# A change to a kernel

A Trainium2 kernel in raw Bass. Each change is traced through the code before it is run; then its result is given, and at the end why.

## The inputs

From the reference program:

~~~python
D_MODEL = 1024
BATCH = 1
SEQ = 2048
DEPTH = 1
CHUNK = 64
MIX_WIDTH = D_MODEL
ATTN_WIDTH = MIX_WIDTH // 2
SGU_WIDTH = MIX_WIDTH - ATTN_WIDTH
HEAD_DIM = 64
N_HEADS = ATTN_WIDTH // HEAD_DIM
KV_HEADS = 2
GQA_GROUP = N_HEADS // KV_HEADS
WINDOW = 128
WINDOW_CHUNKS = WINDOW // CHUNK
ROPE_THETA = 10000.0
SGU_BLOCK = 128
SGU_GROUPS = 4
SGU_GROUP_DIM = SGU_WIDTH // SGU_GROUPS
Q_DIM = N_HEADS * HEAD_DIM
KV_DIM = KV_HEADS * HEAD_DIM
IN_DIM = Q_DIM + 2 * KV_DIM + 2 * SGU_WIDTH
D_FF = int(math.ceil((8 * D_MODEL / 3) / 256) * 256)
NORM_EPS = 1e-6
NEG_INF = -1e30
kernel_name = "hymba_swa_sink_gmlp_sandwich_block"
_drawn_inputs = setup_inputs
def setup_inputs(seed: int = 0) -> dict:
    key = jax.random.key(seed)
    ks = jax.random.split(key, 18)
    f32 = jnp.float32
    def gain(k, n):
        return 1.0 + 0.05 * jax.random.normal(k, (DEPTH, n), f32)
    return {
        "x": jax.random.normal(ks[0], (BATCH, SEQ, D_MODEL), f32),
        "norm_mix_pre": gain(ks[1], D_MODEL),
        "norm_mix_post": gain(ks[2], D_MODEL),
        "w_in": jax.random.normal(ks[3], (DEPTH, D_MODEL, IN_DIM), f32) * D_MODEL ** -0.5,
        "attn_sinks": 0.5 * jax.random.normal(ks[4], (DEPTH, N_HEADS), f32),
        "sgu_ln_g": gain(ks[5], SGU_WIDTH),
        "sgu_ln_b": 0.02 * jax.random.normal(ks[6], (DEPTH, SGU_WIDTH), f32),
        "sgu_w": jax.random.normal(ks[7], (DEPTH, SGU_GROUPS, SGU_BLOCK, SGU_BLOCK), f32) * SGU_BLOCK ** -0.5,
        "sgu_b": 1.0 + 0.1 * jax.random.normal(ks[8], (DEPTH, SGU_GROUPS, SGU_BLOCK), f32),
        "norm_out_attn": gain(ks[9], ATTN_WIDTH),
        "norm_out_sgu": gain(ks[10], SGU_WIDTH),
        "w_out": jax.random.normal(ks[11], (DEPTH, MIX_WIDTH, D_MODEL), f32) * MIX_WIDTH ** -0.5,
        "norm_ffn_pre": gain(ks[12], D_MODEL),
        "norm_ffn_post": gain(ks[13], D_MODEL),
        "w_gate": jax.random.normal(ks[14], (DEPTH, D_MODEL, D_FF), f32) * D_MODEL ** -0.5,
        "w_up": jax.random.normal(ks[15], (DEPTH, D_MODEL, D_FF), f32) * D_MODEL ** -0.5,
        "w_down": jax.random.normal(ks[16], (DEPTH, D_FF, D_MODEL), f32) * D_FF ** -0.5,
    }
def setup_inputs(seed=0):
    import zlib
    import numpy as np
    out = dict(_drawn_inputs(seed))
    spreads = {}
    factors = {'attn_sinks': 8.0, 'sgu_ln_g': 3.015, 'sgu_ln_b': 7.019}
    for name, (base, spread) in spreads.items():
        noise = np.random.default_rng([zlib.crc32(name.encode()), seed]).standard_normal(out[name].shape)
        drawn = base * np.exp(spread * noise) if base else spread * noise
        out[name] = __import__('jax').numpy.asarray(drawn.astype(out[name].dtype))
    for name, factor in factors.items():
        out[name] = (out[name] * factor).astype(out[name].dtype)
    return out
~~~

## The kernel

This version passes the check below. Parts that the changes do not touch are left out, as marked.

~~~python
import numpy as np
import concourse.bass as bass
from concourse import mybir
F32 = mybir.dt.float32
F32R = mybir.dt.float32r
BF16 = mybir.dt.bfloat16
ALU = mybir.AluOpType
ACT = mybir.ActivationFunctionType
AX_X = mybir.AxisListType.X
P = 128
SEQ, D = 2048, 1024
KD = D // P
TILES = SEQ // P
HD, NH, KVH = 64, 8, 2
PAIRS = NH // KVH
AW = NH * HD
SW = 512
SG = SW // P
CH = 64
QKV = AW + 2 * KVH * HD
WIN = QKV + 2 * SW
DFF = 2816
BLK = 1024
NB = SEQ // BLK
BT = BLK // P
BP = BT // 2
GW = 256
NG = DFF // GW
GROUPS = NB * NG
HK = KD // 2
Q = HK * P
ZQ = QKV // 2
NP = TILES // 2
NQ = NP - 1
A11, A12, A22, L1, L2, L3, L4 = range(7)
B12, B22, B11, B21, R3, R1, R2, R4 = range(8)
UP_PRODUCTS = [(A11, B11), (L1, R1), (L2, R2), (L3, R3), (A12, B21), (L4, B22), (A22, R4)]
DOWN_PRODUCTS = [A11, L2, L3, A22, L1, L4, A12]
EPS = 1e-6
NEG = -1e30
def build_kernel(nc, x, x_q, w_uv, w_qkv, w_out, w_gu, w_dn, gain_in, gain_out, post_mix, pre_ffn,
                 post_ffn, sinks, ln_g, ln_b, sgu_wt, sgu_bt, rope, out):
    mix_d = nc.dram_tensor("mix_d", (SEQ, D), F32).ap()
    hl_d = nc.dram_tensor("hl_d", (NP, P, 2, 7, Q), F32).ap()
    x1_d = nc.dram_tensor("x1_d", (SEQ, D), F32).ap()
    h2_d = nc.dram_tensor("h2_d", (NB, P, BP, 7, Q), F32).ap()
    act_d = nc.dram_tensor("act_d", (NB, P, 7, BP, NG, P), F32).ap()
    KB = 1024
    START = 1152
    def at(name, kb, shape, dt=F32):
        return nc.alloc_sbuf_tensor_at(name, [P] + list(shape), dt, offset=START + int(kb * KB))
    w_at = [168 - 16 * i for i in range(7)]
    wu_raw = [at(f"wu_raw{i}", kb + 8, [HK, SW]) for i, kb in enumerate(w_at)]
    wu_lo = [at(f"wu_lo{i}", kb + 8, [HK, SW], F32R) for i, kb in enumerate(w_at)]
    wu_hi = [at(f"wu_hi{i}", kb, [HK, SW], F32R) for i, kb in enumerate(w_at)]
    lb_raw = [at(f"lb_raw{i}", 30 * i, [8, Q]) for i in range(2)]
    lb_lo = [at(f"lb_lo{i}", 30 * i, [8, Q], F32R) for i in range(2)]
    lb_hi = [at(f"lb_hi{i}", 30 * i + 16, [7, Q], F32R) for i in range(2)]
    xs = [at(f"xs{i}", 60 + 4 * i, [D]) for i in range(2)]
    lng, lnb = at("lng", 68, [SW]), at("lnb", 70, [SW])
    bp1, bp5, bu2, bu3 = (at(n, 184 + 2 * i, [SW]) for i, n in enumerate(("bp1", "bp5", "bu2", "bu3")))
    bv12, bv21, bv22 = (at(n, 192 + 2 * i, [SW]) for i, n in enumerate(("bv12", "bv21", "bv22")))
    gu = [at(f"gu{i}", 198 + 2 * i, [SW]) for i in range(2)]
    tn = [at(f"tn{i}", 202 + 2 * i, [SW]) for i in range(2)]
    vn = [at(f"vn{i}", 206 + 2 * i, [SW]) for i in range(2)]
# ... lines 66 to 72 stand in the diff
    wq_in = {q: at(f"wq_in{q}", kb, [HK, ZQ]) for q, kb in ((B22, 8), (B21, 0), (B12, 60), (B11, 22))}
    wq_r1, wq_r2 = at("wq_r1", 16, [HK, ZQ]), at("wq_r2", 22, [HK, ZQ])
    xa_raw = [at(f"xa_raw{i}", w_at[5 + i] + 12, [2, Q]) for i in range(2)]
    aO = at("aO", 0, [AW])
    cs = at("cs", 60, [TILES, 96])
    mixA = [at(f"mixA{i}", 66 + 2 * i, [AW]) for i in range(2)]
    squaresA = at("squaresA", 70, [AW], BF16)
    ap1, ap5, au2, au3 = (at(n, 184 + 1.5 * i, [ZQ]) for i, n in enumerate(("ap1", "ap5", "au2", "au3")))
    ropeA, ropeB = at("ropeA", 190, [AW + P]), at("ropeB", 192.5, [AW + P])
    krot = at("krot", 195, [P])
    z = [at(f"z{i}", 196 + 3 * i, [QKV]) for i in range(2)]
    qrot, qT = at("qrot", 202, [AW]), at("qT", 204, [AW])
    kA = [at(f"kA{i}", 206 + 0.5 * i, [P]) for i in range(2)]
    kB = at("kB", 207, [P])
    vA = [at(f"vA{i}", 207.5 + 0.5 * i, [P]) for i in range(3)]
    vB = [at(f"vB{i}", 209 + 0.5 * i, [P]) for i in range(2)]
    probs = at("probs", 210, [NH * P])
    probsT = at("probsT", 214, [NH * P])
    raw_at = [116, 116, 116, 100, 84, 116, 100, 84]
    wo_hi_at = [180, 148, 168, 176, 156, 136, 144, 124]
    wo_lo_at = [164, 132, 172, 152, 160, 140, 120, 128]
    wout_raw = [at(f"wout_raw{c}", kb, [D]) for c, kb in enumerate(raw_at)]
    wout_hi = [at(f"wout_hi{c}", kb, [D], F32R) for c, kb in enumerate(wo_hi_at)]
    wout_lo = [at(f"wout_lo{c}", kb, [D], F32R) for c, kb in enumerate(wo_lo_at)]
    mixT_hi = [at(f"mixT_hi{i}", 32 + 4 * i, [D], F32R) for i in range(2)]
    mixT_lo = [at(f"mixT_lo{i}", 40 + 4 * i, [D], F32R) for i in range(2)]
    mixin = [at(f"mixin{i}", 48 + 4 * i, [D]) for i in range(2)]
    xres = [at(f"xres{i}", 56 + 4 * i, [D]) for i in range(2)]
    ytmp = at("ytmp", 112, [D])
    quarters = at("quarters", 202, [8, Q])
    postm = at("postm", 188, [D])
    pref = at("pref", 184, [D])
    h2n = at("h2n", 116, [D])
    squares2 = at("squares2", 200, [D], BF16)
    s_at = [0, 16, 64, 168, 152, 120, 136]
    s_raw = [at(f"s_raw{i}", kb + 8, [BP, Q]) for i, kb in enumerate(s_at)]
    s_hi = [at(f"s_hi{i}", kb, [BP, Q], F32R) for i, kb in enumerate(s_at)]
    s_lo = [at(f"s_lo{i}", kb + 8, [BP, Q], F32R) for i, kb in enumerate(s_at)]
    t_at = [80, 32]
    t_raw = [at(f"t_raw{u}", kb, [8, Q]) for u, kb in enumerate(t_at)]
    t_lo = [at(f"t_lo{u}", kb, [8, Q], F32R) for u, kb in enumerate(t_at)]
    t_hi = [at(f"t_hi{u}", kb + 16, [7, Q], F32R) for u, kb in enumerate(t_at)]
    th = [at(f"th{i}", 184 + 2 * i, [512]) for i in range(2)]
    v12, v21, u2, u3, p1, p5, v22 = (at(n, 188 + 2 * i, [512]) for i, n in enumerate(("v12", "v21", "u2", "u3", "p1", "p5", "v22")))
    ac = at("ac", 202, [8, 512])
    sil = at("sil", 110, [4, 512])
    tb_hi_at, tb_lo_at = [0, 22], [80, 44]
    tb_raw = [at(f"tb_raw{i}", kb, [NG, 512]) for i, kb in enumerate(tb_lo_at)]
    tb_sub = [at(f"tb_sub{i}", kb, [NG, 512]) for i, kb in enumerate(tb_hi_at)]
    tb_hi = [at(f"tb_hi{i}", kb, [NG, 512], F32R) for i, kb in enumerate(tb_hi_at)]
    tb_lo = [at(f"tb_lo{i}", kb, [NG, 512], F32R) for i, kb in enumerate(tb_lo_at)]
    sb_raw = [at(f"sb_raw{i}", kb, [NG, P]) for i, kb in enumerate((102, 130))]
    sb_hi = [at(f"sb_hi{i}", kb, [NG, P], F32R) for i, kb in enumerate((66, 119))]
    sb_lo = [at(f"sb_lo{i}", kb + 5.5, [NG, P], F32R) for i, kb in enumerate((66, 119))]
    y = at("y", 144, [TILES, D])
    postf = at("postf", 208, [D])
    squares3 = at("squares3", 212, [D], BF16)
    x1r = [at(f"x1r{i}", 110 + 4 * i, [D]) for i in range(2)]
    place = [218.0]
    def small(name, *shape):
        t = at(name, place[0], shape)
        place[0] += (4 * int(np.prod(shape)) + 31) // 32 * 32 / KB
        return t
    ident = small("ident", P)
# ... lines 137 to 174 left out
    w_sum, w_hi_done, w_split = sem("w_sum"), sem("w_hi_done"), sem("w_split")
# ... lines 176 to 209 left out
    tb_in, tb_sub_in = [sem(f"tb_in{i}") for i in range(4)], pair("tb_sub_in")
    tb_sum, tb_hi_done, tb_split = sem("tb_sum"), sem("tb_hi_done"), sem("tb_split")
    sb_in = pair("sb_in")
    sb_hi_done, sb_split = sem("sb_hi_done"), sem("sb_split")
    dn_done, y_added = sem("dn_done"), sem("y_added")
    ssf_done, msf_ready, rstdf_ready = sem("ssf_done"), sem("msf_ready"), sem("rstdf_ready")
    ssl_done, tail_done = sem("ssl_done"), sem("tail_done")
    yf_done, out_done, x1r_in, out_stored = sem("yf_done"), sem("out_done"), pair("x1r_in"), sem("out_stored")
    def rows(t):
        return bass.ds(t * P, P)
    def flat(ap):
        return ap.rearrange("p a n -> p (a n)")
    def chunk(c):
        return slice(c * P, (c + 1) * P)
    def final_tile(f):
        return 2 * f + 1 if f < TILES // 2 else 2 * f - TILES
    def add_x1(e, f):
        t = final_tile(f)
        e.wait_ge(x1r_in[f % 2], 16 * (f // 2 + 1))
        e.wait_ge(yf_done, f + 1)
        e.tensor_tensor(y[:, t, :], y[:, t, :], x1r[f % 2][:, :], ALU.add).then_inc(out_done, 1)
    def over_groups(e, body):
        for b in range(NB):
            body(b * NG, b, True, False)
            with e.Fori(1, NG - 1) as g:
                body(b * NG + g, b, False, False)
            body(b * NG + NG - 1, b, False, True)
    block = nc.Block()
    with block:
        @block.sync
        def _(e):
            e.dma_start(gq[:, :], gain_in).then_inc(gains_in, 16)
            def load_xq(j):
                if j >= 2:
                    e.wait_ge(in_done, 7 * (j - 1))
                if j >= 3:
                    e.wait_ge(hl_out, 64 * (j - 2))
                e.dma_start(lb_raw[j % 2][:, 0:4, :], x_q[NP - 1 - j, :, :, :]).then_inc(xq_in[j % 2], 16)
            def load_xs(j):
                for par in range(2):
                    if j:
                        e.wait_ge(ssx_done, 2 * j)
                    e.dma_start(xs[par][:, :], x[rows(2 * (NP - 1 - j) + par), :]).then_inc(xs_in[par], 16)
            def store_hl(j, c):
                first, end = ((1, 4), (4, 8))[c]
                e.wait_ge(lsplit, 3 * j + (1, 3)[c])
                e.dma_start(hl_d[NP - 1 - j, :, 0, first - 1:end - 1, :],
                            lb_hi[j % 2][:, first - 1:end - 1, :].bitcast(F32)).then_inc(hl_out, 16)
                e.dma_start(hl_d[NP - 1 - j, :, 1, first - 1:end - 1, :],
                            lb_lo[j % 2][:, first:end, :].bitcast(F32)).then_inc(hl_out, 16)
            def store_mixB(j):
                for i, par in enumerate((1, 0)):
                    e.wait_ge(mix_done, 2 * j + i + 1)
                    e.dma_start(mix_d[rows(2 * (NP - 1 - j) + par), AW:D], sB[par][:, :]).then_inc(mixB_out[par], 16)
            e.dma_start(lb_raw[0][:, 0:2, :], x_q[NP - 1, :, 0:2, :]).then_inc(xq_half, 16)
            e.dma_start(wu_b11[:, 0:2, :], w_uv[2, :, 0:2, :]).then_inc(w_in_loaded[B11], 16)
            e.dma_start(wu_b11[:, 2:4, :], w_uv[2, :, 2:4, :]).then_inc(b11_rest, 16)
            e.dma_start(lb_raw[0][:, 2:4, :], x_q[NP - 1, :, 2:4, :]).then_inc(xq_in[0], 16)
            e.dma_start(wu_b12[:, 0:2, :], w_uv[0, :, 0:2, :]).then_inc(w_in_loaded[B12], 16)
            e.dma_start(wu_b12[:, 2:4, :], w_uv[0, :, 2:4, :]).then_inc(b12_rest, 16)
            for dst, q in ((wu_b22, B22), (wu_b21, B21)):
                e.dma_start(dst[:, :, :], w_uv[q, :, :, :]).then_inc(w_in_loaded[q], 16)
            load_xq(1)
            load_xs(0)
# ... lines 274 to 281 stand in the diff
            load_xs(3)
            for j in range(2, NP - 1):
                load_xq(j + 1)
                if j == 2:
                    store_hl(j, 0)
                    store_hl(j, 1)
                store_mixB(j - 2)
                if j + 2 < NP:
                    load_xs(j + 2)
                if j > 2:
                    store_hl(j, 0)
                    store_hl(j, 1)
            def load_wq(q):
                e.dma_start(wq_in[q][:, :, :], w_qkv[q, :, :, :]).then_inc(w_in_loaded[q], 16)
            e.wait_ge(ssx_done, TILES)
            load_wq(B12)
            e.wait_ge(in_done, 7 * (NP - 2) + 4)
            e.wait_ge(hl_out, 64 * (NP - 2))
            load_wq(B11)
            load_wq(B22)
            e.wait_ge(in_done, 7 * (NP - 2) + 5)
            load_wq(B21)
            store_mixB(NP - 3)
            def load_hl_hi(p):
                b = (p + 1) % 2
                e.dma_start(lb_hi[b][:, :, :].bitcast(F32), hl_d[p, :, 0, :, :]).then_inc(hl_in[b], 16)
            def load_hl_lo(p):
                b = (p + 1) % 2
                e.dma_start(lb_lo[b][:, 1:8, :].bitcast(F32), hl_d[p, :, 1, :, :]).then_inc(hl_in[b], 16)
            def store_mixA(k):
                e.wait_ge(mix_done, TILES + k + 1)
                e.dma_start(mix_d[rows(k), 0:AW], mixA[k % 2][:, :]).then_inc(mixA_out[k % 2], 16)
            def load_mix(k):
                if k < 2:
                    e.wait_ge(in_done, 7 * (2 * NP - 1))
                else:
                    e.wait_ge(mixT_full, 2 * k - 2)
                e.wait_ge(mixA_out[k % 2], 16 * (k // 2 + 1))
                e.wait_ge(mixB_out[k % 2], 16 * NP)
                e.dma_start(mixin[k % 2][:, :], mix_d[rows(k), :]).then_inc(mix_in[k % 2], 16)
            def load_x(k):
                e.dma_start(xres[k % 2][:, :], x[rows(k), :]).then_inc(xres_in[k % 2], 16)
            def load_wout(c):
                if c >= 5:
                    e.wait_ge(wout_split, c - 2)
                elif c in (1, 2):
                    e.wait_ge(wout_split, c)
                e.dma_start(wout_raw[c][:, :], w_out[chunk(c), :]).then_inc(wout_in[c], 16)
            e.wait_ge(w_sum, 4 + 3)
            e.dma_start(cs[:, :, :], rope).then_inc(cs_in, 16)
            e.wait_ge(w_sum, 4 + 4)
            e.wait_ge(w_split, 9 + 3)
            load_hl_hi(1)
            store_mixB(NP - 2)
            e.wait_ge(w_sum, 4 + 4)
            e.wait_ge(w_split, 9 + 6)
            load_hl_lo(1)
            store_mixB(NP - 1)
            for j in range(NP - 1):
                if j + 2 < NP - 1:
                    e.wait_ge(in_done, 7 * (NP + j + 1))
                    load_hl_hi(j + 2)
                    load_hl_lo(j + 2)
                if j == 3:
# ... lines 346 to 510 left out
            for c, half in enumerate((slice(512, D), slice(0, 512))):
# ... lines 512 to 592 left out
                if j:
                    rms_A(2 * j - 1)
                if j + 1 < NP:
                    lower_right(j + 1)
                    rotate(2 * j + 2)
                else:
                    rms_mix(0)
                rms_A(2 * j)
            rms_y(0)
            rms_A(TILES - 1)
            for k in range(1, TILES):
                rms_mix(k)
                rms_y(k)
            e.wait_ge(ssy_done, TILES)
            for f in range(TILES):
                e.wait_ge(msf_ready, f + 1)
                if f >= 2:
                    e.wait_ge(yf_done, f - 1)
                e.tensor_tensor(rstdf[:, f % 2:f % 2 + 1], msf[:, f % 2:f % 2 + 1], mhalf[:, 0:1],
                                ALU.pow).then_inc(rstdf_ready, 1)
                if f < TILES - 1:
                    add_x1(e, f)
        @block.scalar
        def _(e):
            def first_hi(h):
                e.wait_ge((xq_half, xq_in[0])[h], 16)
                quads = slice(2 * h, 2 * h + 2)
                for k in range(HK):
                    ins = e.activation(lb_hi[0][:, quads, chunk(k)], lb_raw[0][:, quads, chunk(k)], ACT.Copy,
                                       scale=gq[:, 8 * h + k:8 * h + k + 1])
                ins.then_inc(lhi_done, 2 - h)
            def scale_xq(j):
                q = lb_raw[j % 2]
                e.wait_ge(xq_in[j % 2], 16 * (j // 2) + 16)
                for kh in range(2):
                    for k in range(HK):
                        quads = q[:, 2 * kh:2 * kh + 2, k * P:(k + 1) * P]
                        ins = e.activation(quads, quads, ACT.Copy, scale=gq[:, 8 * kh + k:8 * kh + k + 1])
                ins.then_inc(xq_scaled, 1)
            def left_hi(j, c):
                b = j % 2
                first, end = ((1, 4), (4, 6), (6, 8))[c]
                if c:
                    e.wait_ge(lsum_done, 4 * (j - 1) + 2 * c)
                else:
                    e.wait_ge(xq_scaled, j)
                if 2 <= j < NP:
                    e.wait_ge(in_done, 7 * (j - 1))
                    if j >= 3:
                        e.wait_ge(hl_out, 64 * (j - 2))
                e.activation(lb_hi[b][:, first - 1:end - 1, :], lb_raw[b][:, first:end, :], ACT.Copy).then_inc(lhi_done, 1)
            def wu_hi_part(slot, src, ks=slice(0, HK)):
                e.activation(wu_hi[slot][:, ks, :], src[:, ks, :], ACT.Copy).then_inc(w_hi_done, 1)
            def stats_x(j):
                if j:
                    e.wait_ge(rstdx_ready, j)
                for par in range(2):
                    e.wait_ge(xs_in[par], 16 * (j + 1))
                    e.activation(squaresx[par][:, :], xs[par][:, :], ACT.Square,
                                 accum_out=ssx[:, par:par + 1]).then_inc(ssx_done, 1)
                e.wait_ge(ssx_done, 2 * j + 2)
                e.activation(msx[:, :], ssx[:, :], ACT.Copy, scale=1.0 / D, bias=EPS).then_inc(msx_ready, 1)
            def uv_copy(j, c):
                e.wait_ge(in_done, 7 * j + c + 1)
# ... lines 657 to 663 stand in the diff
                if j and par:
                    e.wait_ge(rsmix_ready, j)
                e.activation(squaresB[par][:, :], sB[par][:, :], ACT.Square, accum_out=ssB[:, par:par + 1]).then_inc(ssmix_done, 1)
            def mean_B(j):
                e.wait_ge(ssmix_done, 2 * j + 2)
                e.activation(msB[:, :], ssB[:, :], ACT.Copy, scale=1.0 / SW, bias=EPS).then_inc(msmix_ready, 1)
            def mix_B(j):
                e.wait_ge(rsmix_ready, j + 1)
                for par in (1, 0):
                    e.activation(sB[par][:, :], sB[par][:, :], ACT.Copy, scale=rsB[:, par:par + 1]).then_inc(mix_done, 1)
            def gelu_v(j, par):
                r = rstdx[:, 2 * (NP - 1 - j) + par:2 * (NP - 1 - j) + par + 1]
                dst = (bv12, bv22)[par]
                if par:
                    e.wait_ge(rstdx_ready, j + 1)
                if j:
                    e.wait_ge((v12_first, v22_first)[par], j)
                    e.activation(dst[:, :], dst[:, :], ACT.Gelu, scale=r).then_inc(gel_done, 1)
# ... lines 682 to 688 stand in the diff
                if j == 0:
                    e.wait_ge(in_done, 6 + par)
                    src = GU[0][3 * par]
                elif par:
                    e.wait_ge(v21_first, j)
                    src = bv21[:, :]
                else:
                    e.wait_ge(in_done, 7 * j + 5)
                    src = GU[j % 2][0]
                if j:
                    e.wait_ge(sB_done, 2 * j)
                e.activation(gu[par][:, :], src, ACT.Gelu, scale=r).then_inc(gel_done, 1)
            def wq_hi_part(i):
                e.wait_ge(in_done, 7 * (NP - 1) + i + 1)
                t = UP_PRODUCTS[i][1]
                if t < R3:
                    src = wq_in[t]
                    e.wait_ge(w_in_loaded[t], 32 if t != B11 else 32)
                else:
                    src = {R1: wq_r1, R2: wq_r2}[t] if t in (R1, R2) else wq_raw[i]
                    e.wait_ge(w_sum, 4 + {R1: 1, R2: 2, R3: 3, R4: 4}[t])
                e.activation(wq_hi[i][:, :, :], src[:, :, :], ACT.Copy).then_inc(w_hi_done, 1)
            e.wait_ge(gains_in, 16)
            first_hi(0)
            e.wait_ge(w_in_loaded[B11], 16)
            wu_hi_part(0, wu_b11, slice(0, 2))
            e.wait_ge(b11_rest, 16)
            wu_hi_part(0, wu_b11, slice(2, 4))
            first_hi(1)
            e.wait_ge(w_in_loaded[B12], 16)
            e.activation(wu_hi[6][:, 0:2, :], wu_b12[:, 0:2, :], ACT.Copy).then_inc(b12_hi, 1)
            e.wait_ge(b12_rest, 16)
            wu_hi_part(6, wu_b12, slice(2, 4))
            e.wait_ge(w_in_loaded[B22], 16)
            wu_hi_part(5, wu_b22)
            e.wait_ge(w_in_loaded[B21], 16)
            wu_hi_part(4, wu_b21)
            scale_xq(1)
            e.wait_ge(w_sum, 1)
            wu_hi_part(1, wu_raw[1])
# ... lines 729 to 743 stand in the diff
            gelu_u(0, 1)
            uv_copy(1, 1)
            scale_xq(2)
            left_hi(2, 0)
            gelu_v(1, 1)
            stats_x(2)
            left_hi(2, 1)
            left_hi(2, 2)
            gelu_u(1, 0)
            gelu_v(1, 0)
            gelu_u(1, 1)
            squares_B(0, 1)
            squares_B(0, 0)
            mean_B(0)
            for j in range(2, NP):
                ahead = j + 1 < NP
                if j == 2:
                    mix_B(0)
                uv_copy(j, 0)
                if j == 2:
                    scale_xq(j + 1)
                elif ahead:
                    stats_x(j + 1)
                else:
                    wq_hi_part(0)
                uv_copy(j, 1)
                if ahead:
                    if j > 2:
                        scale_xq(j + 1)
                    left_hi(j + 1, 0)
                    if j == 2:
                        stats_x(j + 1)
                else:
                    wq_hi_part(1)
                    wq_hi_part(2)
                squares_B(j - 1, 1)
                gelu_v(j, 1)
                if ahead:
                    left_hi(j + 1, 1)
                else:
                    wq_hi_part(3)
                gelu_u(j, 0)
                squares_B(j - 1, 0)
                mean_B(j - 1)
                if ahead:
                    left_hi(j + 1, 2)
                else:
                    wq_hi_part(4)
                mix_B(j - 1)
                gelu_v(j, 0)
                if not ahead:
                    wq_hi_part(5)
                gelu_u(j, 1)
            def qkv_copy(p, c):
                e.wait_ge(in_done, 7 * (NP + p) + c + 1)
                e.wait_ge((u2_first, v22_first)[c], NQ + p)
                e.activation((ap1, ap5)[c][:, :], QB[c], ACT.Copy).then_inc(in_copied, 1)
            def upper_left(p):
                e.wait_ge(in_done, 7 * (NP + p) + 5)
                if p:
                    e.wait_ge(rope_mul, 6 * p - 3)
                else:
                    e.wait_ge(sB_done, TILES)
                e.activation(z[0][:, 0:ZQ], QB[0], ACT.Copy).then_inc(z11_done, 1)
# ... lines 808 to 853 left out
            def again_hi(c):
# ... lines 855 to 859 left out
                else:
                    left_hi(NP, c)
# ... lines 862 to 1088 left out
        def _(e):
            def first_lo(h):
                e.wait_ge(lhi_done, 2 + h)
                quads = slice(2 * h, 2 * h + 2)
                for k in range(HK):
# ... lines 1094 to 1111 left out
                e.wait_ge(lhi_done, 3 * j + c + 1)
                e.tensor_tensor(lb_lo[b][:, first:end, :], lb_raw[b][:, first:end, :],
                                lb_hi[b][:, first - 1:end - 1, :].bitcast(F32), ALU.subtract).then_inc(lsplit, 1)
            def wu_lo_part(slot, src, done, ks=slice(0, HK)):
                e.wait_ge(w_hi_done, done)
                e.tensor_tensor(wu_lo[slot][:, ks, :], src[:, ks, :], wu_hi[slot][:, ks, :].bitcast(F32),
                                ALU.subtract).then_inc(w_split, 1)
            def wu_sum(i):
                if i == 1:
                    e.wait_ge(b11_rest, 16)
                    for ks in (slice(0, 2), slice(2, 4)):
                        e.wait_ge(w_in_loaded[B12] if ks.start == 0 else b12_rest, 16)
                        ins = e.tensor_tensor(wu_raw[1][:, ks, :], wu_b12[:, ks, :], wu_b11[:, ks, :], ALU.subtract)
                        if ks.start == 0:
                            wu_lo_part(5, wu_b22, 4)
                    ins.then_inc(w_sum, 1)
                if i == 2:
                    e.wait_ge(w_in_loaded[B22], 16)
                    e.wait_ge(w_sum, 1)
                    e.tensor_tensor(wu_raw[2][:, :, :], wu_b22[:, :, :], wu_raw[1][:, :, :],
                                    ALU.subtract).then_inc(w_sum, 1)
                if i == 3:
                    e.tensor_tensor(wu_raw[3][:, :, :], wu_b22[:, :, :], wu_b12[:, :, :], ALU.subtract).then_inc(w_sum, 1)
                if i == 6:
                    e.wait_ge(w_in_loaded[B21], 16)
                    e.wait_ge(w_sum, 2)
                    e.wait_ge(in_done, 3)
                    e.tensor_tensor(wu_raw[6][:, :, :], wu_b21[:, :, :], wu_raw[2][:, :, :],
                                    ALU.subtract).then_inc(w_sum, 1)
            def gate(j, par):
                n = 2 * j + 1 - par
                bank = GU[j % 2][2 + par]
                e.wait_ge(g_full, n + 1)
                e.wait_ge(gel_done, 4 * j + (2, 4)[par])
                if j:
                    e.wait_ge(mixB_out[par], 16 * j)
                for g in range(SG):
                    ins = e.scalar_tensor_tensor(out=sB[par][:, chunk(g)], in0=bank[:, chunk(g)], scalar=sgub[:, g:g + 1],
                                                 in1=gu[par][:, chunk(g)], op0=ALU.add, op1=ALU.mult)
                ins.then_inc(sB_done, 1)
            def norm_stats(j, par):
                n = 2 * j + 1 - par
                src = (bv12, bv22)[par]
                e.wait_ge(gel_done, 4 * j + (3, 1)[par])
                e.bn_stats(st6[:, par, :], src[:, :]).then_inc(norm_step, 1)
                e.wait_ge(norm_step, 4 * n + 1)
                e.bn_aggr(mv[:, par, :], st6[:, par, :]).then_inc(norm_step, 1)
                e.wait_ge(norm_step, 4 * n + 2)
                e.tensor_scalar(varm[:, par:par + 1], mv[:, par, 1:2], EPS, None, ALU.add).then_inc(norm_step, 1)
                if n == 0:
                    e.wait_ge(consts, 16 * 6)
                e.scalar_tensor_tensor(out=tn[par][:, :], in0=src[:, :], scalar=mv[:, par, 0:1], in1=lng[:, :],
                                       op0=ALU.subtract, op1=ALU.mult).then_inc(norm_step, 1)
            def normed(j, par):
                n = 2 * j + 1 - par
                e.wait_ge(rstdv_ready, n + 1)
                e.wait_ge(norm_step, 4 * n + 4)
                if j:
                    e.wait_ge(g_full, n - 1)
                else:
                    e.wait_ge(w_sum, 4)
                e.scalar_tensor_tensor(out=vn[par][:, :], in0=tn[par][:, :], scalar=rstdv[:, par:par + 1], in1=lnb[:, :],
                                       op0=ALU.mult, op1=ALU.add).then_inc(vn_ready, 1)
            def uv_u2(j):
# ... lines 1176 to 1182 stand in the diff
                e.wait_ge(u2_first, j)
                if j > 1:
                    e.wait_ge(v22_first, j - 1)
                e.tensor_tensor(bu3[:, :], GU[j % 2][3], bu2[:, :], ALU.add).then_inc(u3_first, 1)
            def uv_corner(j):
                e.wait_ge(in_copied, 2 * j)
                e.wait_ge(u3_first, j)
                e.wait_ge(norm_step, 4 * (2 * j - 1))
                e.tensor_tensor(bv22[:, :], bu3[:, :], bp5[:, :], ALU.add).then_inc(v22_first, 1)
            def uv_upper(j):
                e.wait_ge(in_done, 7 * j + 6)
                e.wait_ge(norm_step, 8 * j)
                e.tensor_tensor(bv12[:, :], GU[j % 2][1], bu2[:, :], ALU.add).then_inc(v12_first, 1)
            def uv_lower(j):
                e.wait_ge(in_done, 7 * j + 7)
                e.wait_ge(gel_done, 4 * j)
                e.tensor_tensor(bv21[:, :], GU[j % 2][3], bu2[:, :], ALU.add).then_inc(v21_first, 1)
            def wq_sum(t):
                if t == R1:
                    e.wait_ge(in_done, 7 * (NP - 1))
                    e.wait_ge(w_in_loaded[B12], 32)
                    e.wait_ge(w_in_loaded[B11], 32)
                    e.tensor_tensor(wq_r1[:, :, :], wq_in[B12][:, :, :], wq_in[B11][:, :, :],
                                    ALU.subtract).then_inc(w_sum, 1)
                if t == R2:
                    e.wait_ge(w_in_loaded[B22], 32)
                    e.wait_ge(w_split, 9 + 1)
                    e.wait_ge(w_sum, 4 + 1)
                    e.tensor_tensor(wq_r2[:, :, :], wq_in[B22][:, :, :], wq_r1[:, :, :],
                                    ALU.subtract).then_inc(w_sum, 1)
                if t == R3:
                    e.wait_ge(in_done, 7 * (NP - 1) + 4)
                    e.tensor_tensor(wq_raw[3][:, :, :], wq_in[B22][:, :, :], wq_in[B12][:, :, :],
                                    ALU.subtract).then_inc(w_sum, 1)
                if t == R4:
                    e.wait_ge(in_done, 7 * NP)
                    e.wait_ge(w_in_loaded[B21], 32)
                    e.wait_ge(w_sum, 4 + 2)
                    e.tensor_tensor(wq_raw[6][:, :, :], wq_in[B21][:, :, :], wq_r2[:, :, :],
                                    ALU.subtract).then_inc(w_sum, 1)
            def wq_lo_part(i):
                t = UP_PRODUCTS[i][1]
                src = wq_in[t] if t < R3 else {R1: wq_r1, R2: wq_r2}[t] if t in (R1, R2) else wq_raw[i]
                e.wait_ge(w_hi_done, 9 + i + 1)
                e.tensor_tensor(wq_lo[i][:, :, :], src[:, :, :], wq_hi[i][:, :, :].bitcast(F32), ALU.subtract).then_inc(w_split, 1)
            e.wait_ge(gains_in, 16)
            first_lo(0)
            wu_lo_part(0, wu_b11, 1, slice(0, 2))
            wu_lo_part(0, wu_b11, 2, slice(2, 4))
            first_lo(1)
            e.wait_ge(b12_hi, 1)
            e.tensor_tensor(wu_lo[6][:, 0:2, :], wu_b12[:, 0:2, :], wu_hi[6][:, 0:2, :].bitcast(F32),
                            ALU.subtract).then_inc(b12_split, 1)
            wu_lo_part(6, wu_b12, 3, slice(2, 4))
            wu_sum(1)
            wu_lo_part(4, wu_b21, 5)
            wu_sum(2)
            left_sums(1)
# ... lines 1241 to 1252 stand in the diff
            normed(0, 1)
            uv_corner(1)
            norm_stats(0, 0)
            left_sums(2)
            normed(0, 0)
            left_lo(2, 0)
            norm_stats(1, 1)
            uv_upper(1)
            left_lo(2, 1)
            gate(0, 1)
            gate(0, 0)
            uv_lower(1)
            left_lo(2, 2)
            normed(1, 1)
            norm_stats(1, 0)
            normed(1, 0)
            for j in range(2, NP):
                ahead = j + 1 < NP
                if not ahead:
                    wq_sum(R1)
                    wq_lo_part(0)
                    wq_sum(R2)
                uv_u2(j)
                gate(j - 1, 1)
                if ahead:
                    left_sums(j + 1)
                uv_u3(j)
                uv_corner(j)
                if ahead:
                    left_lo(j + 1, 0)
                else:
                    wq_lo_part(1)
                    wq_sum(R3)
                gate(j - 1, 0)
                if ahead:
                    norm_stats(j, 1)
                    left_lo(j + 1, 1)
                    uv_upper(j)
                    left_lo(j + 1, 2)
                    normed(j, 1)
                    norm_stats(j, 0)
                    uv_lower(j)
                    normed(j, 0)
                else:
                    uv_upper(j)
                    norm_stats(j, 1)
                    wq_lo_part(2)
                    normed(j, 1)
                    uv_lower(j)
                    wq_sum(R4)
                    wq_lo_part(3)
                    norm_stats(j, 0)
                    wq_lo_part(4)
                    normed(j, 0)
            def qkv_u2(p):
                e.wait_ge(in_done, 7 * (NP + p) + 3)
                e.wait_ge(in_copied, 2 * (NQ + p) + 1)
                e.tensor_tensor(au2[:, :], QB[2], ap1[:, :], ALU.add).then_inc(u2_first, 1)
            def qkv_u3(p):
                e.wait_ge(in_done, 7 * (NP + p) + 4)
                e.wait_ge(u2_first, NQ + p + 1)
                if p:
                    e.wait_ge(v22_first, NQ + p)
# ... lines 1316 to 1564 left out
            def t_lo_parts(n, u):
                e.wait_ge(tsum_done, 4 * n + 4)
                for c, (first, end) in enumerate(((1, 4), (4, 6), (6, 8))):
# ... lines 1568 to 1786 left out
            for c, half in enumerate((slice(512, D), slice(0, 512))):
# ... lines 1788 to 1791 left out
        def _(e):
# ... lines 1793 to 1799 left out
            def uv_first():
# ... lines 1801 to 1803 left out
                for left, bank in first:
                    for k in range(HK):
# ... lines 1806 to 1810 left out
                for left, bank in first:
                    for k in range(HK):
# ... lines 1813 to 1819 left out
                for slot, split, lefts, banks in ((6, 3, (1, 0), (c12, c22)), (5, 4, (2, 3), (c12, c22)),
# ... lines 1821 to 1823 left out
                    for left, bank in zip(lefts, banks):
                        for k in range(HK):
# ... lines 1826 to 1832 left out
                            ins = e.matmul(bank, lo, wu_hi[slot][:, k, :], start=False, stop=slot < 6 and k == HK - 1,
                                           skip_group_check=True)
                        ins.then_inc(in_done, 1)
            def uv_product(j, i):
# ... lines 1837 to 1857 left out
                for k in range(HK):
# ... lines 1859 to 1862 left out
                    ins = e.matmul(bank, lo, wu_hi[i][:, k, :], start=False, stop=k == HK - 1, skip_group_check=True)
# ... lines 1864 to 1891 left out
            def qkv_product(p, i, ks=range(HK)):
# ... lines 1893 to 1914 left out
                for k in ks:
# ... lines 1916 to 1919 left out
                    ins = e.matmul(bank, lo, wq_hi[i][:, k, :], start=False, stop=k == HK - 1, skip_group_check=True)
                if ks[-1] == HK - 1:
# ... lines 1922 to 1933 left out
            def scores(k):
# ... lines 1935 to 1942 left out
                for i in range(PAIRS):
                    for half, window in enumerate((kA[k % 2], kB)):
# ... lines 1945 to 1956 left out
            def weighted(k):
# ... lines 1958 to 1965 left out
                for h in range(NH):
                    kv = h // PAIRS
                    for half, vals in enumerate((vA[k % 3], vB[k % 2])):
# ... lines 1969 to 2071 left out
            def up_half(n, g, u, first, begin):
                for i, (s, t) in enumerate(UP_PRODUCTS):
# ... lines 2074 to 2095 left out
                    for k in range(HK):
# ... lines 2097 to 2100 left out
                        ins = e.matmul(bank, lo, s_hi[i][:, :, w], start=False, stop=k == HK - 1, skip_group_check=True)
# ... lines 2102 to 2135 left out
def kernel(x, norm_mix_pre, norm_mix_post, w_in, attn_sinks, sgu_ln_g, sgu_ln_b, sgu_w, sgu_b,
# ... lines 2137 to 2141 left out
    def halves(w, n):
        w = w.reshape(2, HK, P, 2, n).transpose(0, 3, 2, 1, 4)
        return np.stack([w[0, 1], w[1, 1], w[0, 0], w[1, 0]])
    def quads(w):
        w = np.asarray(w)[0].reshape(2, HK, P, NG, 2, P).transpose(3, 2, 0, 4, 1, 5)
# ... lines 2147 to 2149 left out
    arrays = {
        "x": np.asarray(x)[0],
        "x_q": np.asarray(x)[0].reshape(NP, 2, P, 2, HK, P).transpose(0, 5, 1, 3, 4, 2)
        .reshape(NP, P, 4, Q)[:, :, [2, 0, 1, 3]],
        "w_uv": halves(np.asarray(w_in)[0][:, QKV:], SW), "w_qkv": halves(np.asarray(w_in)[0][:, :QKV], ZQ),
# ... lines 2155 to 2171 left out
~~~

## The check

Each version is built for the chip and then run in the instruction-level simulator with its race detector on. The run must end, and the outputs must be finite and agree with the reference within bounds. A version can fail by a data race, a semaphore race, a deadlock, NaN or inf, wrong values, a read of memory that it has not written, or a refusal by the build. The simulator fills memory that was never written with NaN and refuses most reads of bytes that still belong to an earlier tile.

## Change 1, to the kernel above

~~~diff
--- before.py
+++ after.py
@@ -66,7 +66,7 @@
     sB = [at(f"sB{i}", 210 + 2 * i, [SW]) for i in range(2)]
     squaresx = [at(f"squaresx{i}", 60 + 4 * i, [D], BF16) for i in range(2)]
     squaresB = [at(f"squaresB{i}", 216 + i, [SW], BF16) for i in range(2)]
-    wu_b22, wu_b11, wu_b21, wu_b12 = (at(n, 184 + 8 * i, [HK, SW]) for i, n in enumerate(("wu_b22", "wu_b11", "wu_b21", "wu_b12")))
+    wu_b22, wu_b11, wu_b21, wu_b12 = (at(n, 184 + 8 * i, [HK, SW]) for i, n in enumerate(("wu_b11", "wu_b22", "wu_b21", "wu_b12")))
     wq_raw = [at(f"wq_raw{i}", kb + 6, [HK, ZQ]) for i, kb in enumerate(w_at)]
     wq_lo = [at(f"wq_lo{i}", kb + 6, [HK, ZQ], F32R) for i, kb in enumerate(w_at)]
     wq_hi = [at(f"wq_hi{i}", kb, [HK, ZQ], F32R) for i, kb in enumerate(w_at)]
@@ -274,8 +274,8 @@
             e.dma_start(sgu_w[:, :, :], sgu_wt).then_inc(consts, 16)
             for dst, src in ((sgub, sgu_bt), (sinkb, sinks), (lng, ln_g), (lnb, ln_b), (gcol_out, gain_out)):
                 e.dma_start(dst[:, :], src).then_inc(consts, 16)
+            load_xq(2)
             load_xs(1)
-            load_xq(2)
             load_xs(2)
             store_hl(1, 0)
             store_hl(1, 1)
@@ -657,7 +657,7 @@
                 if j > 1:
                     e.wait_ge((u2_first, v22_first)[c], j - 1)
                 if j == 1:
-                    e.wait_ge(w_sum, 4)
+                    e.wait_ge(w_sum, 1)
                 e.activation((bp1, bp5)[c][:, :], GU[j % 2][c], ACT.Copy).then_inc(in_copied, 1)
             def squares_B(j, par):
                 e.wait_ge(sB_done, 2 * j + 2 - par)
@@ -682,7 +682,7 @@
                 else:
                     e.wait_ge(in_done, 4 + par)
                     e.wait_ge(w_split, 2)
-                    e.wait_ge(w_sum, 1)
+                    e.wait_ge(w_sum, 4)
                     e.activation(dst[:, :], GU[0][1 + par], ACT.Gelu, scale=r).then_inc(gel_done, 1)
             def gelu_u(j, par):
                 r = rstdx[:, 2 * (NP - 1 - j) + par:2 * (NP - 1 - j) + par + 1]
@@ -729,15 +729,15 @@
             left_hi(1, 0)
             e.wait_ge(w_sum, 2)
             wu_hi_part(2, wu_raw[2])
+            left_hi(1, 1)
+            left_hi(1, 2)
             stats_x(0)
-            left_hi(1, 1)
-            stats_x(1)
-            left_hi(1, 2)
             e.wait_ge(w_sum, 3)
-            wu_hi_part(3, wu_raw[3])
-            e.wait_ge(w_sum, 4)
             wu_hi_part(6, wu_raw[6])
             uv_copy(1, 0)
+            e.wait_ge(w_sum, 4)
+            wu_hi_part(3, wu_raw[3])
+            stats_x(1)
             gelu_v(0, 1)
             gelu_u(0, 0)
             gelu_v(0, 0)
@@ -1176,7 +1176,7 @@
                 e.wait_ge(in_done, 7 * j + 3)
                 e.wait_ge(in_copied, 2 * j - 1)
                 if j == 1:
-                    e.wait_ge(w_sum, 4)
+                    e.wait_ge(w_sum, 1)
                 e.tensor_tensor(bu2[:, :], GU[j % 2][2], bp1[:, :], ALU.add).then_inc(u2_first, 1)
             def uv_u3(j):
                 e.wait_ge(in_done, 7 * j + (5 if j == 1 else 4))
@@ -1241,12 +1241,12 @@
             left_lo(1, 0)
             wu_lo_part(1, wu_raw[1], 6)
             left_lo(1, 1)
-            wu_sum(3)
             wu_sum(6)
             wu_lo_part(2, wu_raw[2], 7)
+            wu_sum(3)
             left_lo(1, 2)
-            wu_lo_part(3, wu_raw[3], 8)
-            wu_lo_part(6, wu_raw[6], 9)
+            wu_lo_part(3, wu_raw[3], 9)
+            wu_lo_part(6, wu_raw[6], 8)
             uv_u2(1)
             norm_stats(0, 1)
             uv_u3(1)
~~~

### Trace

1. Hunks in order.
- Line 69: swaps two name strings in the `wu_b*` tuple (region 184 to 216 KB).
- Sync queue: `load_xq(2)` moves above `load_xs(1)` (`lb_raw[0]`, `xs`).
- `uv_copy`: wait at j == 1 goes from `w_sum` 4 to 1 (`bp1`, `bp5`).
- `gelu_v` at j == 0: `w_sum` 1 to 4 (`bv12`, `bv22`).
- Scalar prologue: `left_hi(1, 1)` and `left_hi(1, 2)` go before `stats_x(0)`; hi part 6 precedes `uv_copy(1, 0)`; hi part 3 and `stats_x(1)` follow it.
- `uv_u2`: `w_sum` 4 to 1 (`bu2`).
- Vector prologue: `wu_sum(6)`, lo part 2, `wu_sum(3)`; lo part 3 waits `w_hi_done` 9 and lo part 6 waits 8.

2. Where do the weights lie now? The target list is still `wu_b22, wu_b11, wu_b21, wu_b12`, with offsets 184 + 8i. So `wu_b22` is at 184-192, `wu_b11` at 192-200, `wu_b21` at 200-208 and `wu_b12` at 208-216. Only the label strings moved; they remain distinct, and no address changed.

3. Overlays: `bp1` 184, `bp5` 186, `bu2` 188 and `bu3` 190 lie in `wu_b22`. `bv12` 192, `bv21` 194, `bv22` 196 and `gu[0]` 198 lie in `wu_b11`. `gu[1]` is in `wu_b21`.

4. Recount of `w_sum` on Vector: sum 1 gives 1, sum 2 gives 2, sum 6 gives 3, sum 3 gives 4. Scalar waits 3 before hi part 6 and 4 before hi part 3, which matches. `w_hi_done`: 0 gives 1 and 2, slot 6 gives 3, slot 5 gives 4, slot 4 gives 5, slot 1 gives 6, slot 2 gives 7, R4 gives 8, R3 gives 9. Lo parts wait 9 for R3 and 8 for R4, also matching. The `w_split` order is unchanged, R3 at 8 and R4 at 9.

5. Does hi part 3 behind `uv_copy(1, 0)` form a cycle? That copy waits `in_done` 8. The printed part of `uv_first` uses slots 6 and 5 with the direct blocks, and B11 and B21 sit in slots 0 and 4; slot 3 holds R3, which a direct product does not use. `uv_u3` waits 7 * j + 5 at j == 1, consistent with R3 coming late. Product (1, 0) is A11 by B11. The PE's exact waits are left out; the printed lines show no cycle.

6. Does the sync move starve anything? `load_xq(2)` waits `in_done` 7, which does not depend on `xs`. `load_xs(1)` then waits `ssx_done` 2, given by `stats_x(0)`, and feeds `stats_x(1)`, now after `uv_copy(1, 0)`. No loop is seen.

7. Who still reads `wu_b22` when `bp1` is written? `wu_sum(3)` computes `wu_b22[:, :, :], wu_b12[:, :, :]` subtract, and it is the fourth sum. Scalar at `uv_copy(1, 0)` has passed `e.wait_ge(w_sum, 3)`, then its own `e.wait_ge(w_sum, 1)` and `in_done` 8. None of these covers sum 3.

8. Can `in_done` 8 carry the order? Product 0 needs A11, at index 0 of `lb_hi`, split by `left_lo(1, 0)`, plus slot 0 weights. Both precede `wu_sum(3)` on Vector. A wait on `w_split` 7 would show only lo part 2, also before it. A wait on 8 could not be met, since lo part 3 needs hi part 3 behind this copy. An unneeded wait on `left_lo(1, 2)` would order it, and no printed line calls for one. So `bp1[:, :]` (184-186 KB) may be written while Vector reads `wu_b22[:, 0, :]`. The engines run independently and are ordered only by semaphores.

9. Other overlays: `bu2` is written by Vector after its wait for `w_hi_done` 9, which Scalar's hi part 3 gives behind the wait for `w_sum` 4, so sum 3 is covered. `bp5` follows Scalar's wait for 4. `gelu_v(0, 1)` writes `bv22` in `wu_b11`, whose readers are covered by `w_split` 2 and `w_sum` 4. `gu[1]` over `wu_b21` follows sum 6 and lo part 4, covered by that same 4. The old copy wait of 4 was what guarded `wu_b22`.

10. The waits suit exchanged addresses, yet the addresses were not exchanged. The forecast is an unordered write-after-read between Scalar's `bp1` copy and Vector's `wu_sum(3)`, flagged by the race detector before any value comparison. The residual doubt is the omitted PE waits.

Verdict before the run: it fails with a data race (chance of passing: 8 in 100).

### Result

The version read memory that it had not written, or went out of bounds.

~~~text
RuntimeError: Attempt to read data for sbuf tensor wu_b11_99 (id: 56) accessed memory that's potentially conflicting with
  - bp1_80 (line 51, 
~~~

## Trying a fix

Steps 2, 7 and 8 found it: the message's wu_b11_99 is the swapped label of variable wu_b22 at 184 KB, overwritten by bp1_80 before wu_sum(3) reads. The message is cut after line 51. The target names must be exchanged too, so the new waits suit the addresses.

~~~diff
--- before.py
+++ after.py
@@ -67,5 +67,5 @@
     squaresx = [at(f"squaresx{i}", 60 + 4 * i, [D], BF16) for i in range(2)]
     squaresB = [at(f"squaresB{i}", 216 + i, [SW], BF16) for i in range(2)]
-    wu_b22, wu_b11, wu_b21, wu_b12 = (at(n, 184 + 8 * i, [HK, SW]) for i, n in enumerate(("wu_b11", "wu_b22", "wu_b21", "wu_b12")))
+    wu_b11, wu_b22, wu_b21, wu_b12 = (at(n, 184 + 8 * i, [HK, SW]) for i, n in enumerate(("wu_b11", "wu_b22", "wu_b21", "wu_b12")))
     wq_raw = [at(f"wq_raw{i}", kb + 6, [HK, ZQ]) for i, kb in enumerate(w_at)]
     wq_lo = [at(f"wq_lo{i}", kb + 6, [HK, ZQ], F32R) for i, kb in enumerate(w_at)]
~~~

With B11 at 184 to 192 KB, bp1, bp5, bu2 and bu3 cover a block last read by sum 1, which w_sum 1 covers. B22 then lies under bv12, bv21, bv22 and gu[0]; sum 3 is its last reader, and gelu_v waits for w_sum 4. Space and counts are unchanged. The left-out PE waits could hide a second fault in the reordered R3 and R4 parts, but the printed counts agree, so a pass is likely. Chance of passing: 90 in 100.

The patched version passed the check.

The pass confirms that exchanging the two targets removes the refused read and that the reordered R3 and R4 parts run with the loosened waits, whose left-out PE side the forecast had flagged as a risk. It is a run in the simulator; the patched version was not run on a chip. The patch cures the fault, adds no wait and gives up no part of the change. No hunk was tested alone.

## Why change 1 failed

The rule comes from the code and from the Trainium skill's overview, "Trainium Architecture — The Big Picture": engines run in parallel, and only semaphores order one against another. Before the change, two waits for `w_sum` 4 held the `bp1` write behind all four sums: the one in `uv_copy`, and the one that Scalar passed before `wu_hi_part(6, wu_raw[6])`, ahead of `uv_copy(1, 0)`. The change lowered the first and moved the second behind the copy. On a chip the unordered sum could take `bp1` values into R3 and give wrong output; that was not run.

The trace in hindsight. Steps 7 and 8 reached the right pair, and the counts of `w_sum`, `w_hi_done` and `w_split` in step 4 hold on recount.

The false step is 10: "flagged by the race detector before any value comparison". It assumed, without checking, that an unordered overlap is always reported as a race. `bp1` and `wu_b22` are separate tensors allocated over the same bytes, and the check also refuses a read of bytes held by another tensor. The printed order made that plausible: Vector has `wu_lo_part(2, wu_raw[2], 7)` between `wu_sum(6)` and `wu_sum(3)`, while Scalar goes from hi part 6 to the copy. If the write lands first, the late read is refused, which is the result shown and not the data race that the verdict named. Step 2 noted the new labels but did not follow them to a report naming `wu_b11`. The printed part of the message does not name the reading instruction; that it is `wu_sum(3)` follows from the printed order, in which it is the last reader of `wu_b22`.

The last sentence of step 9 is also false in naming the copy's wait alone as the guard of `wu_b22`: in the old Scalar order the wait for 4 before hi part 6 guarded it as well, so restoring only the copy's wait was not the one way back to the old order.

The trace named no second fault, and the pass of the patched version shows none.

To carry over. When waits are loosened to suit swapped buffers, check that the Python variables changed offsets and not only the label strings, then list each old buffer's last reader against the first overlay write. If that read can come after the write, expect a refused read of another tensor's bytes as well as a race report.
